# A change to a kernel

A Trainium2 kernel in Tile. Each change is traced through the code before it is run; then its result is given, and at the end why.

## The inputs

From the reference program:

~~~python
D_MODEL = 1024
BATCH = 1
SEQ = 1024
DEPTH = 2
HEAD_DIM = 128
EPS = 1e-6
ROPE_THETA = 500000.0
ROT_DIM = HEAD_DIM // 4
N_MEM = 256
MEM_HEADS = 4
DIL_GROUPS = ((128, 1), (512, 4), (2048, 16))
A_HEADS = 4
POOL_SIZES = (2, 4, 8, 16)
POOL_CH = 128
CHUNK = 128
C_GROUPS = 8
C_CH = 128
A_WIDTH = A_HEADS * HEAD_DIM
B_WIDTH = len(POOL_SIZES) * POOL_CH
C_WIDTH = C_GROUPS * C_CH
M_WIDTH = MEM_HEADS * HEAD_DIM
EVEN_MIX = A_WIDTH + B_WIDTH + M_WIDTH
ODD_MIX = C_WIDTH + M_WIDTH
A_QK_WIDTH = 2 * len(DIL_GROUPS) * A_WIDTH
EVEN_IN = A_QK_WIDTH + A_WIDTH + B_WIDTH + M_WIDTH + EVEN_MIX
ODD_IN = 2 * C_WIDTH + M_WIDTH + ODD_MIX
N_EVEN = (DEPTH + 1) // 2
N_ODD = DEPTH // 2
kernel_name = "hybrid_dilated_pool_gmlp_trunk"
_first_inputs = setup_inputs
_narrow_inputs = setup_inputs
~~~

The reference program's inputs, by name, type and shape:

~~~text
x: float32 [1, 1024, 1024]
mem: float32 [1, 256, 1024]
positions: int32 [1, 1024]
g_mem: float32 [1024]
even_norm_g: float32 [1, 1024]
even_w_in: float32 [1, 1024, 6144]
even_w_pool: float32 [1, 4, 128, 128]
even_pool_scale: float32 [1, 512]
even_w_mem_kv: float32 [1, 1024, 1024]
even_w_out: float32 [1, 1536, 1024]
odd_norm_g: float32 [1, 1024]
odd_w_in: float32 [1, 1024, 4096]
odd_ln_g: float32 [1, 1024]
odd_ln_b: float32 [1, 1024]
odd_w_s: float32 [1, 8, 128, 128]
odd_b_s: float32 [1, 8, 128]
odd_w_mem_kv: float32 [1, 1024, 1024]
odd_w_out: float32 [1, 1536, 1024]
final_norm_g: float32 [1024]
~~~

## The kernel

This version passes the check below. Parts that the changes do not touch are left out, as marked.

~~~python
from contextlib import ExitStack
from itertools import chain
import concourse.bass as bass
import concourse.tile as tile
from concourse import mybir
from concourse._compat import with_exitstack
F32 = mybir.dt.float32
F32R = mybir.dt.float32r
BF = mybir.dt.bfloat16
I32 = mybir.dt.int32
AF = mybir.ActivationFunctionType
OP = mybir.AluOpType
AX = mybir.AxisListType
EPS = 1e-6
SCALE = 128.0 ** -0.5
NEG = -1e36
PI = 3.141592653589793
MAGIC = 12582912.0
BIG = MAGIC * 1024.0
INV2PI_DIGITS = 159154943091895335768883763372514362034459645740456448747667344
KMIN = -3.0e38
W2 = 10
UB = 4
OY = 16
# ... lines 25 to 31 stand in the diff
    out, at = [], 14
    for _ in range(n):
        q = int(x * 2 ** at)
        out.append(float(Fraction(q, 2 ** at)))
        x -= Fraction(q, 2 ** at)
        at += 12
    return out
@with_exitstack
def trunk(ctx, tc, A):
    nc = tc.nc
    PS = bass.MemoryType.PSUM
    V, S, G, T, D = nc.vector, nc.scalar, nc.gpsimd, nc.tensor, nc.sync
    def pool(name, side="left"):
        st = ExitStack()
        return st, st.enter_context(tc.tile_pool(name=name, bufs=1, side=side, reuse_waits="tile"))
    fix = ctx.enter_context(tc.tile_pool(name="fix", bufs=1))
    psum = ctx.enter_context(tc.tile_pool(name="psum", bufs=1, space=PS))
    dram = ctx.enter_context(tc.tile_pool(name="dram", bufs=1, space=bass.MemoryType.DRAM))
    def bank(tag):
        return psum.tile([128, 512], F32, name=tag, tag=tag, bufs=dict(pj=4, s=2, tr=1, pv=1)[tag])
    def dt(name, shape):
        return dram.tile(shape, F32, name=name)
    mkv_d = dt("mkv_d", [2, 128, 2, 1024])
    v_d = dt("v_d", [1024, 512])
    qk_d = dt("qk_d", [6, 4, 128, 1024])
    num_d = dt("num_d", [4, 2, 128, 1024])
    st1_d = dt("st1_d", [2, 4, 1024])
    st2_d = dt("st2_d", [2, 4, 1024])
# ... lines 60 to 65 left out
    def at(t, off, ap):
        return bass.AP(tensor=t.tensor, offset=t.offset + off, ap=ap)
    ident = fix.tile([128, 128], F32, name="ident")
# ... lines 69 to 75 left out
    fix_r = ctx.enter_context(tc.tile_pool(name="fix_r", bufs=1, side="right", reuse_waits="tile"))
# ... lines 77 to 86 left out
    def split(raw, hi, lo, e=V):
        S.activation(hi, raw, AF.Copy)
        e.tensor_tensor(lo, raw, hi.bitcast(F32), op=OP.subtract)
    def w2(raw, e=V):
        hi = fix.tile([128, 4, 128], F32R, name="wh", tag="w2", bufs=W2)
        lo = fix.tile([128, 4, 128], F32R, name="wl", tag="w2", bufs=W2)
# ... lines 93 to 106 left out
    def prep_steps(i):
# ... lines 108 to 115 left out
        s3 = t()
        V.tensor_tensor(s3, a11, a21, op=OP.subtract)
        yield
        o[7] = w2(s3)
        s1 = t()
        V.tensor_tensor(s1, a21, a22, op=OP.add)
        s2 = t()
        V.tensor_tensor(s2, s1, a11, op=OP.subtract)
        yield
        o[6] = w2(s2)
        yield
        o[4] = w2(a22)
        yield
        o[5] = w2(s1)
        s4 = t()
        V.tensor_tensor(s4, a12, s2, op=OP.subtract)
        yield
        o[2] = w2(a12)
        yield
        o[3] = w2(s4)
    WC = [8]
# ... lines 137 to 142 left out
    sub, add = OP.subtract, OP.add
    def out_pieces(l, w, h):
        for j in range(6):
            for c in range(2):
                src = [at(w, h[q][j] * 131072 + c * 256, [[1024, 128], [512, 2], [1, 256]]) for q in range(2)]
                dst = at(wt_d, ((l * 6 + j) * 128) * 2048 + c * 256, [[2048, 128], [512, 4], [1, 256]])
                yield src, dst, ((3, 3, 1, sub), (1, 1, 0, sub), (0, 3, 0, add), (2, 2, 0, sub))
    def v_pieces(w):
        for c in range(2):
            for q in range(4):
                src = [at(w, h * 524288 + c * 131072 + q * 256, [[1024, 128], [262144, 2], [1, 256]]) for h in range(2)]
                dst = at(ws_d, c * 524288 + q * 256, [[4096, 128], [1024, 4], [1, 256]])
                yield src, dst, ((3, 2, 3, add), (2, 0, 2, sub), (0, 3, 0, sub), (1, 1, 0, sub))
    def sums_of(p, pieces):
        prev = None
        for src, dst, f in chain(pieces, ((None, None, None),)):
# ... lines 159 to 162 left out
                    D.dma_start(t[:, 2 * q:2 * q + 2, :], src[q])
            yield
            if prev:
                tt, dd, ff = prev
                for n, (o, x, y, op) in enumerate(ff):
                    V.tensor_tensor(tt[:, o, :], tt[:, x, :], tt[:, y, :], op=op)
                    if n == 1:
                        yield
                D.dma_start(dd, tt)
# ... lines 172 to 177 stand in the diff
        assert seq[i][0] is src and seq[i][1] == idx
        for _ in prep_steps(i):
            pass
        o = ops.pop(i)
        nxt = prep_steps(i + 1)
        def step():
# ... lines 184 to 189 stand in the diff
        u = lambda nm: up[0].tile([128, 512], F32, name=nm, tag="u", bufs=UB)
# ... lines 191 to 196 stand in the diff
        a, b, e = bank("pj"), bank("pj"), bank("pj")
        prod(a, 1, B11, True)
        m1 = u("m1")
        S.activation(m1, a, AF.Copy)
        step()
        prod(b, 7, TX[1], True)
        m7 = u("m7")
        S.activation(m7, b, AF.Copy)
        step()
        prod(a, 6, TX[0], False)
        u2 = u("u2")
        V.tensor_tensor(u2, a, m7, op=OP.add)
        step()
        prod(e, 4, TX[2], True)
        d, f = dst(1, 0)
        V.tensor_tensor(d, f(e), f(u2), op=OP.add)
        step()
        prod(a, 5, T1, False)
        d, f = dst(1, 1)
        V.tensor_tensor(d, f(a), f(m7), op=OP.add)
        step()
        raw_pair(i + 2)
        prod(b, 2, B21, True)
        d, f = dst(0, 0)
        V.tensor_tensor(d, f(b), f(m1), op=OP.add)
        step()
        prod(a, 3, B22, False)
        d, f = dst(0, 1)
        S.activation(d, f(a), AF.Copy)
        for _ in nxt:
            pass
    up = [None]
    def pair_tiles(p, src, idx, tag, bufs, permuted=False):
        xs = [p.tile([128, 1024], F32, name="X", tag=tag, bufs=bufs) for _ in range(2)]
        def dst(blk, half):
            if permuted:
                d = xs[blk].rearrange("p (r q) -> p r q", r=4)[:, :, half * 128:half * 128 + 128]
                return d, lambda t: t.rearrange("p (q r) -> p r q", r=4)
            return xs[blk][:, half * 512:(half + 1) * 512], lambda t: t
        pair(src, idx, dst)
        return xs
    def open_T(p):
        tt = {j: (p.tile([128, 4, 512], F32R, name=f"t{j}h"), p.tile([128, 4, 512], F32R, name=f"t{j}l")) for j in (1, 0, 2)}
        txs[0] = [tt[j] for j in range(3)]
    def make_T(p):
        w = lambda nm: p.tile([128, 512], F32, name=nm, tag="tt", bufs=6)
        B = lambda kh, th: [x[kh][:, :, th * 512:th * 512 + 512].bitcast(F32) for x in (hTh, hTl)]
        b11, b12, b21, b22 = B(0, 0), B(0, 1), B(1, 0), B(1, 1)
        sub, add = OP.subtract, OP.add
        t1s = []
        place = lambda k: split(t1s[k], hTh[0][:, k, 512:], hTl[0][:, k, 512:])
        for k in range(4):
# ... lines 249 to 253 left out
            t1s.append(t1)
# ... lines 255 to 260 left out
            for j, x in ((1, w12), (0, w22), (2, w21)):
                split(x, txs[0][j][0][:, k, :], txs[0][j][1][:, k, :])
        return place
    def make_T2(p):
        w = lambda nm: p.tile([128, 512], F32, name=nm, tag="tt", bufs=3)
        B = lambda kh, th: [x[kh][:, :, th * 512:th * 512 + 512].bitcast(F32) for x in (hTh, hTl)]
        b11, b12, b21, b22 = B(0, 0), B(0, 1), B(1, 0), B(1, 1)
        sub, add = OP.subtract, OP.add
        t2s = [p.tile([128, 512], F32, name="t2", tag="tk", bufs=4) for k in range(4)]
        for k in range(4):
# ... lines 271 to 275 left out
            split(w11, hTh[0][:, k, 512:], hTl[0][:, k, 512:])
            V.tensor_tensor(t2, t2, w11, op=sub)
            split(t2, txs[0][0][0][:, k, :], txs[0][0][1][:, k, :])
        yield
        for k in range(4):
# ... lines 281 to 283 left out
            split(w11, txs[0][1][0][:, k, :], txs[0][1][1][:, k, :])
        yield
        for k in range(4):
# ... lines 287 to 289 left out
            split(w21, txs[0][2][0][:, k, :], txs[0][2][1][:, k, :])
    def rms_rstd(p, x, junk):
        ss = p.tile([128, 1], F32, name="ss", tag="ss", bufs=4)
        S.activation(junk, x, AF.Square, accum_out=ss)
        rs = p.tile([128, 1], F32, name="rs", tag="rs", bufs=4)
        V.tensor_scalar(ss, ss, 1.0 / 1024.0, EPS, op0=OP.mult, op1=OP.add)
        G.tensor_tensor(rs, ss, nhalf[:, 0:1], op=OP.pow)
        return rs
    def rms_part(p, x, junk):
        ss = p.tile([128, 1], F32, name="sp", tag="sp", bufs=4)
        S.activation(junk, x, AF.Square, accum_out=ss)
        V.tensor_scalar(ss, ss, 1.0 / 1024.0, EPS, op0=OP.mult, op1=OP.add)
        return ss
    def rms_join(p, x, junk, part):
        ss = p.tile([128, 1], F32, name="ss", tag="ss", bufs=4)
        S.activation(junk, x, AF.Square, accum_out=ss)
        rs = p.tile([128, 1], F32, name="rs", tag="rs", bufs=4)
        V.scalar_tensor_tensor(ss, ss, 1.0 / 1024.0, part, op0=OP.mult, op1=OP.add)
        G.tensor_tensor(rs, ss, nhalf[:, 0:1], op=OP.pow)
        return rs
    def norm_T(*a):
        for _ in norm_steps(*a):
            pass
    def norm_steps(p, x, gb, hT_hi, hT_lo, t, part=None, h=None):
# ... lines 314 to 316 left out
        V.scalar_tensor_tensor(h, x, rs, gb, op0=OP.mult, op1=OP.mult)
        yield
        for kk in range(2):
            pt = bank("s" if kk == 0 else ("tr", "pv")[t % 2])
            for k in range(4):
                T.transpose(pt[:, k * 128:(k + 1) * 128], h[:, (kk * 4 + k) * 128:(kk * 4 + k + 1) * 128], ident)
# ... lines 323 to 325 left out
            S.activation(oh, p3, AF.Copy)
            V.tensor_tensor(ol, p3, oh.bitcast(F32), op=OP.subtract)
    def chunk(p, src, e=V):
# ... lines 329 to 333 left out
        lo = p.tile([128, 1024], F32R, name="wcl", tag="wc", bufs=WC[0])
        split(raw, hi, lo, e)
        return [[x[:, c * 512:(c + 1) * 512] for c in range(2)] for x in (hi, lo)]
    def tok512(ps, hi_src, lo_src, chunks, t):
        ts = slice(t * 128, (t + 1) * 128)
        for k in range(8):
            wh, wl = chunks[k // 2]
            c = k % 2
            hi, lo = hi_src[k // 4][:, k % 4, ts], lo_src[k // 4][:, k % 4, ts]
            T.matmul(ps, hi, wh[c], start=(k == 0), stop=False)
            T.matmul(ps, hi, wl[c], start=False, stop=False)
# ... lines 345 to 391 stand in the diff
               [(1, 0, 2), (1, 1, 2), (2, 0, 2), (2, 1, 2)],
               [(0, 0, 2), (0, 1, 2), (0, 0, 3), (0, 1, 3)],
               [(1, 0, 3), (1, 1, 3), (2, 0, 3), (2, 1, 3)]]
    B23 = [0, 2, 3, 5]
    B1 = [(1, 0), (1, 2), (4, 0), (4, 2)]
    qkp = []
    for b in batches:
# ... lines 399 to 405 stand in the diff
    for n, i in A1B:
        plan(A["we"], (base[n] + i, base[n] + i + 1))
    for i in (0, 2):
        plan(A["wo"], (8 + i, 9 + i))
        plan(A["wo"], (20 + i, 21 + i))
    for g in range(0, 8, 2):
        plan(A["wo"], (g, g + 1))
        plan(A["wo"], (12 + g, 13 + g))
    WC[0] = 4
    s0, p0 = pool("p0")
    sx, xn = pool("xn", "right")
    sm, pm = pool("pm", "right")
# ... lines 418 to 421 left out
    for t in range(2):
        m = xn.tile([128, 1024], F32, name="xt", tag="xt", bufs=3)
        D.dma_start(m, A["mem"][t * 128:(t + 1) * 128, :])
        mem_t.append(m)
        if t == 0:
            D.dma_start(gb, bcast(A["g_mem"], 1024))
            D.dma_start(ident, A["ident"])
# ... lines 429 to 436 left out
    def m_w(raw):
        o = []
        for c in range(2):
            hi = p0.tile([128, 4, 128], F32R, name="mwh", tag="mw", bufs=MW)
            lo = p0.tile([128, 4, 128], F32R, name="mwl", tag="mw", bufs=MW)
            f = "p k c -> p (k c)"
            split(raw[:, c * 512:(c + 1) * 512], hi.rearrange(f), lo.rearrange(f))
            o.append((hi, lo))
# ... lines 445 to 448 left out
    def rope_angles():
        C = inv2pi_pieces(5)
        sw = [fix.tile([128, 512], F32, name="sw", tag="sw", bufs=3) for _ in range(3)]
# ... lines 452 to 464 left out
        V.tensor_tensor(a2, ang, a1f, op=OP.subtract)
        V.tensor_scalar(fr, a1f, C[4], None, op0=OP.mult)
# ... lines 467 to 482 left out
        S.activation(sn, fr, AF.Sin, scale=2 * PI)
        V.tensor_scalar(tt, fr, -1.0, None, op0=OP.mult)
        V.tensor_tensor(tt, tt, fr, op=OP.max)
        S.activation(cs, tt, AF.Sin, scale=-2 * PI, bias=halfpi)
    def mem_kv(l):
        for h in range(4):
            o = m_w(m_raw(A["kv1k" if l == 0 else "kv2k"][h]))
            ps = bank("pj")
            for k in range(8):
                hi, lo = o[k // 4]
# ... lines 493 to 532 left out
    for _ in prep_steps(0):
# ... lines 534 to 541 left out
    def rope_tables():
        sn, cs = sncs[:, 0, :], sncs[:, 1, :]
        for kind, src, dst, dstB in (("c", cs, Ct, CtB), ("s", sn, St, StB)):
            ex = pq.tile([128, 8, 4, 2, 16], F32, name="ex", tag="rope", bufs=3)
            s3 = src.rearrange("p (t f) -> p t f", t=8)
# ... lines 547 to 560 left out
        for dst, dstB in ((Ct, CtB), (St, StB)):
            V.tensor_copy(dstB.rearrange("p (r q) -> p r q", r=4), dst.rearrange("p (q r) -> p r q", r=4))
            yield
    def project_batch(bi, between=None):
        bo = batches[bi][0][0] != 0
        tiles = []
        for half in range(2):
            if half and between:
                side[0] = between()
            tiles += pair_tiles(pq, A["we"], qkp[bi * 2 + half], "X", 6, permuted=bo)
        g = pq.tile([128, 1024], F32, name="rg", tag="rope", bufs=3)
        for i, x in enumerate(tiles):
            D.dma_start(g[i * 32:(i + 1) * 32, :], x[96:128, :])
            D.dma_start(qk_d[bi, i, 0:96, :], x[0:96, :])
        return rotate(bi, g, CtB if bo else Ct, StB if bo else St)
    def rotate(bi, g, C, S_):
        w = pq.tile([128, 1024], F32, name="rw", tag="rope", bufs=3)
        yield
        yield
        V.stream_shuffle(w, g, [(i + 16) % 32 for i in range(32)])
        yield
        V.tensor_tensor(g, g, C, op=OP.mult)
        yield
        V.tensor_tensor(w, w, S_, op=OP.mult)
        yield
        V.tensor_tensor(g, g, w, op=OP.add)
        for i in range(4):
            D.dma_start(qk_d[bi, i, 96:128, :], g[i * 32:(i + 1) * 32, :])
    sums = sums_of(pq, chain(v_pieces(A["wov"]), out_pieces(0, A["woute"], H1)))
    for bi in range(6):
        side[1] = project_batch(bi, rope_tables if bi == 0 else None)
        if bi == 0:
            for _ in side[0]:
                pass
        side[0] = sums
    for x in side:
        for _ in x:
            pass
    sq.close()
    sb, pb = pool("pb")
    sat, pat = pool("pat", "right")
    msk = pat.tile([128, 768], BF, name="msk")
    D.dma_start(msk, A["mask23"])
    msk1 = pat.tile([128, 256], BF, name="msk1")
    D.dma_start(msk1, A["mask1"])
    icnt = pat.tile([128, 4, 16], F32, name="icnt")
    D.dma_start(icnt, A["icnt"])
    def softmax_tile(P, sl, mask, st, i):
        V.tensor_tensor_reduce(out=P, in0=sl, in1=mask, scale=1.0, scalar=KMIN, op0=OP.add, op1=OP.max,
                               accum_out=st[:, 0, i:i + 1])
        nm = pat.tile([128, 1], F32, name="nm", tag="nm", bufs=4)
        V.tensor_scalar(nm, st[:, 0, i:i + 1], -SCALE, None, op0=OP.mult)
        S.activation(P, P, AF.Exp, bias=nm, scale=SCALE, accum_out=st[:, 1, i:i + 1])
    def stats_out(st, d, h):
        tr = bank("tr")
        T.transpose(tr[:16, :128], st.rearrange("p a b -> p (a b)"), ident)
        row = pat.tile([16, 128], F32, name="row", tag="row", bufs=1)
        V.tensor_copy(row, tr[:16, :128])
# ... lines 619 to 708 stand in the diff
        t = p.tile([128, 1024], F32, name="gt", tag=tag, bufs=bufs)
        S.activation(t, z, AF.Tanh, scale=0.5)
        V.scalar_tensor_tensor(t, t, 1.0, z, op0=OP.add, op1=OP.mult)
        return t
    def y_out(p, l, r, o, z):
        t = gate(p, z, "t", 2)
        V.scalar_tensor_tensor(o, o, 0.5, t, op0=OP.mult, op1=OP.mult)
        D.dma_start(y_d[l][r], o)
# ... lines 717 to 725 stand in the diff
        c = pat.tile([16, 1024], F32, name="cw", tag="sl", bufs=2)
        r1 = c[:, :256].rearrange("p (a t) -> p a t", a=2)
        r2 = c[:, 256:512].rearrange("p (a r q) -> p a r q", a=2, r=4)
        w = c[:, 512:].rearrange("p (b r q) -> p b r q", b=4, r=4)
        D.dma_start(r1, at(st1_d, h0 * 1024, [[128, 16], [4096, 2], [1, 128]]))
        for a in range(2):
# ... lines 732 to 800 stand in the diff
        lo = p.tile([128, 512], F32R, name=tag + "l", tag=tag, bufs=n)
        split(src, hi, lo)
        return hi, lo
    def half_raw(src):
        raw = fix.tile([128, 1024], F32, name="raw", tag="raw", bufs=3)
        D.dma_start(raw[:, :512], src)
        return raw[:, :512]
    def out_first(p, w, h):
        return [to_ops(p, "ow", OW, half_raw(w[h[0][j], :, :512])) for j in range(6)]
    def out_proj(l, w, pw, first, h, x_src, g, sink, ahead=None):
# ... lines 811 to 813 left out
        y4 = [fix.tile([128, 4, 1024], F32, name="y4", tag="hT", bufs=4) for _ in range(3)]
# ... lines 815 to 817 left out
        sub, add = OP.subtract, OP.add
# ... lines 819 to 822 left out
        def prep(p, j):
            if p == 1:
                return yop(half_raw(yd[h[0][j], :, 512:])), first[j]
            if p == 7:
                D.dma_start(yt[j], yd[h[0][j]])
                s3 = fix.tile([128, 512], F32, name="sw", tag="sw", bufs=3)
                V.tensor_tensor(s3, q11[j], q21[j], op=sub)
                return yop(s3), wop(wsum(j, 3))
# ... lines 831 to 843 left out
        def mm(ps, i, op, start, stop):
            (yh, yl), (wh, wl) = op
            c = slice(i * 128, i * 128 + 128)
            T.matmul(ps, yh[:, c], wh, start=start, stop=False, skip_group_check=True)
            T.matmul(ps, yh[:, c], wl, start=False, stop=False, skip_group_check=True)
            T.matmul(ps, yl[:, c], wh, start=False, stop=stop, skip_group_check=True)
        a = [bank("pj") for _ in range(4)]
# ... lines 851 to 856 left out
        lo, hi = slice(0, 512), slice(512, 1024)
        order = (1, 7, 6, 2, 5, 4, 3)
        into = {1: ((0, lo),), 7: ((4, hi), (4, lo)), 6: ((4, lo),), 2: ((0, lo),), 5: ((4, hi),), 4: ((4, lo),)}
        ops = [prep(1, j) for j in range(6)]
        pf = gb = None
        for n, p in enumerate(order):
            b = a if p in (1, 6, 5, 3) else [bank(k) for k in ("s", "s", "tr", "pv")]
            nxt = []
            if p == 3:
                if ahead:
                    ahead()
                parts = [rms_part(pf, x[i][:, lo], m_tmp()) for i in range(4)]
                for i in range(4):
# ... lines 870 to 872 left out
                    late.append(sink(pf, gb, 4 + i, x[i], parts[i]))
                    next(late[-1], None)
                    for g_ in (late[i], late[4] if i == 2 else None):
                        for _ in g_ or ():
                            pass
                break
            for j in range(6):
                nxt.append(prep(order[n + 1], j))
# ... lines 881 to 893 left out
            if p == 4:
                late = [sink(pf, gb, i, x[4 + i], None) for i in range(4)]
                for g_ in late:
                    next(g_, None)
            ops = nxt
        sf.close()
        sxo.close()
        so.close()
# ... lines 902 to 908 stand in the diff
        D.dma_start(x1_d[t * 128:(t + 1) * 128, :], x)
        h = fix.tile([128, 1024], F32, name="raw", tag="raw", bufs=3) if t > 4 else None
        yield from norm_steps(p, x, gb, hTh, hTl, t, part, h)
    HB[0] = 5
    v_first = []
    def v_op(src):
        hi = fix.tile([128, 512], F32R, name="wvh", tag="w2", bufs=W2)
        lo = fix.tile([128, 512], F32R, name="wvl", tag="w2", bufs=W2)
        split(src, hi, lo)
        return hi, lo
    def v_ahead():
        for c in range(2):
            raw = load_raw(A["wov"][c])
            for q in range(2):
                v_first.append(v_op(raw[:, q * 512:(q + 1) * 512]))
    late_T = out_proj(0, A["woute"], pw, first, H1, A["x"], A["g_odd"], sink_mid, v_ahead)
    sw_.close()
    sln, pln = pool("pln", "right")
# ... lines 927 to 932 left out
    stt, ptt = pool("ptt2", "right")
    svv, pvv = pool("pvv", "right")
    def v_proj():
        rows = {}
        add = OP.add
        def wv(src):
            raw = pvv.tile([128, 1024], F32, name="vs", tag="vs", bufs=5)
# ... lines 940 to 950 left out
        a = [bank("pj") for _ in range(4)]
# ... lines 952 to 955 left out
        def out(i, tb, half, src, m=None):
            t = i + 4 * tb
            vt = pa.tile([128, 512], F32, name="vt", tag="u", bufs=UB)
            if m is None:
                S.activation(vt, src, AF.Copy)
            else:
                V.tensor_tensor(vt, src, m, op=add)
            V.bn_stats(lnst[:, t, half, :], vt)
            D.dma_start(v2_d[t * 128:(t + 1) * 128, half * 512:(half + 1) * 512], vt)
        order = (1, 2, 3, 5, 6, 7, 4)
        mk = make_T2(ptt)
        ops = v_first
        for n, p in enumerate(order):
            b = [bank(k) for k in ("s", "s", "tr", "pv")] if p in (3, 5) else a
            nxt = []
            for j in range(4):
# ... lines 972 to 974 left out
                for i in range(4):
                    c = slice(i * 128, i * 128 + 128)
                    xh, xl = rhs[p][j][0][:, c], rhs[p][j][1][:, c]
                    first = j == 0 and p in (1, 3, 5, 6)
# ... lines 979 to 996 left out
            if n == 0:
                for g_ in late_T:
                    for _ in g_:
                        pass
            if n in (1, 3, 4):
                next(mk, None)
# ... lines 1003 to 1005 left out
        for _ in prep_steps(cur[0]):
            pass
    v_proj()
    svv.close()
    stt.close()
    sb, pb = pool("pb2")
    sr, pr_ = pool("pr2", "right")
# ... lines 1013 to 1017 left out
    def spatial():
        lh2 = pb.tile([2, 8, 128], F32, name="lh2", tag="t", bufs=2)
        rh2 = pb.tile([2, 8, 128], F32, name="rh2", tag="t", bufs=2)
# ... lines 1021 to 1024 left out
        G.affine_select(out=wsT, in_=wsT, compare_op=OP.is_ge, fill=0.0, base=0, pattern=[[0, 8], [1, 128]],
                        channel_multiplier=-1)
        yield
# ... lines 1028 to 1031 left out
        V.scalar_tensor_tensor(lr[:, 1], mvv[:, :, 0], -1.0, lr[:, 0], op0=OP.mult, op1=OP.mult)
        yield
        for a in range(2):
            pr = bank("pv")
            T.matmul(pr[:1, :], ones, wsT[:, a * 4:a * 4 + 4, :].rearrange("p g t -> p (g t)"), start=True, stop=True)
            V.tensor_copy(rh2[0:1, a * 4:a * 4 + 4, :].rearrange("p g t -> p (g t)"), pr[:1, :])
            yield
        for a in range(2):
            pr = bank("pv")
            for g in range(4):
                T.matmul(pr[:, g * 128:(g + 1) * 128], lh2[:, a * 4 + g, :], rh2[:, a * 4 + g, :], start=True, stop=True)
            V.tensor_copy(Bg[:, a * 4:a * 4 + 4, :].rearrange("p g t -> p (g t)"), pr)
            yield
    st_, pmm = pool("pmm", "right")
# ... lines 1046 to 1053 stand in the diff
    def mixed(g, out):
        vgs = []
        for q in range(2):
            vg = pc_.tile([128, 8, 128], F32, name="vg", tag="vg", bufs=2)
            D.dma_start(vg, at(v2_d, (g + q) * 128, [[1024, 128], [128 * 1024, 8], [1, 128]]))
            vgs.append(vg)
        yield
        for q, vg in enumerate(vgs):
            for n in range(8):
                V.tensor_scalar(vg[:, n, :], vg[:, n, :], lr[:, 0, n:n + 1], lr[:, 1, n:n + 1], op0=OP.mult, op1=OP.add)
            mx = pc_.tile([128, 8, 128], F32, name="mx", tag="mx", bufs=2)
            out.append(mx.rearrange("p n t -> p (n t)"))
            yield
            for a in range(2):
                pm_ = bank(("s", "s", "tr", "pv")[q * 2 + a])
                for n in range(4):
                    T.matmul(pm_[:, n * 128:(n + 1) * 128], vg[:, a * 4 + n, :], wsT[:, g + q, :], start=True, stop=True)
                V.scalar_tensor_tensor(mx[:, a * 4:a * 4 + 4, :], pm_.rearrange("p (n t) -> p n t", n=4),
                                       smalls[:, 4 + g + q:5 + g + q], Bg[:, g + q:g + q + 1, :].to_broadcast([128, 4, 128]),
                                       op0=OP.mult, op1=OP.add)
                yield
    spre, ppre = pool("ppre", "right")
    side[0] = sums_of(ppre, out_pieces(1, A["wouto"], H2))
    mx = []
    side[1] = mixed(0, mx)
    next(side[1])
    for g in range(0, 8, 2):
        us = pair_tiles(pb, A["wo"], (g, g + 1), "X", 4)
        for _ in side[1]:
            pass
        for q in range(2):
            V.tensor_tensor(us[q], us[q], mx[q], op=OP.mult)
        if g < 6:
            mx = []
            side[1] = mixed(g + 2, mx)
            next(side[1])
        if g == 6:
            for _ in side[0]:
                pass
            spre.close()
            sc.close()
            sr.close()
            sln.close()
            sw_, pw = pool("ow1", "right")
            first = out_first(pw, A["wouto"], H2)
        for q, z in enumerate(pair_tiles(pb, A["wo"], (12 + g, 13 + g), "X", 4)):
            y_out(pb, 1, g + q, us[q], z)
    sb.close()
    sa.close()
    def sink_out(p, gb, t, x, part):
        h = p.tile([128, 1024], F32, name="h", tag="h", bufs=2)
        rs = rms_rstd(p, x, h) if part is None else rms_join(p, x[:, 512:], h[:, 512:], part)
        for c in ((slice(0, 1024),) if part is None else (slice(0, 512), slice(512, 1024))):
            V.scalar_tensor_tensor(x[:, c], x[:, c], rs, gb[:, c], op0=OP.mult, op1=OP.mult)
# ... lines 1108 to 1111 left out
def _layout(inp):
# ... lines 1113 to 1156 left out
    for hf in range(2):
        off = qq + 128 * hf - np.arange(128 * hf + 128)[None, :]
# ... lines 1159 to 1174 left out
~~~

## The check

Each version is built for the chip and then run in the instruction-level simulator with its race detector on. The run must end, and the outputs must be finite and agree with the reference within bounds. A version can fail by a data race, a semaphore race, a deadlock, NaN or inf, wrong values, a read of memory that it has not written, or a refusal by the build. The simulator fills memory that was never written with NaN and refuses most reads of bytes that still belong to an earlier tile. Tile gives a tile its slot at its first write; tiles of one tag take their slots in the order in which the code first writes them, while other ready work may be reordered; a deadlock over slots is found when the kernel is built.

## Change 1, to the kernel above

~~~diff
--- before.py
+++ after.py
@@ -25,7 +25,7 @@
 OW = 14
 MR = 6
 MW = 16
-TASKS = "A0 X0 P0 B0 Z0 X2 A1 B1 W0 P2 B2 A2 A3 C0 Z2 Y0 Q0 B3 W2 S0 M0 N0 Q2 M2 C2 N2 Y2".split()
+PAIRS = "X0 Z0 X2 Z2 Y0 Q0 N0 Q2 N2 Y2".split()
 def inv2pi_pieces(n):
     from fractions import Fraction
     x = Fraction(INV2PI_DIGITS, 10 ** 63)
@@ -172,6 +172,23 @@
                 yield
             prev = (t, dst, f)
     side = [iter(()), iter(())]
+    units, flying, dense = [], [], [False]
+    def turn():
+        for g in list(flying):
+            try:
+                next(g)
+            except StopIteration:
+                flying.remove(g)
+        if units:
+            g = units.pop(0)()
+            next(g)
+            flying.append(g)
+    def land():
+        while units or flying:
+            turn()
+    def drain(n):
+        for _ in side[n]:
+            pass
     def pair(src, idx, dst):
         i = cur[0]
         cur[0] += 1
@@ -184,6 +201,7 @@
             next(nxt, None)
             for x in side:
                 next(x, None)
+            turn()
         quad = lambda kk, c: [(hTh[kk][:, k, c:c + 512], hTl[kk][:, k, c:c + 512]) for k in range(4)]
         B11, T1, B21, B22 = quad(0, 0), quad(0, 512), quad(1, 0), quad(1, 512)
         TX = [[(x[:, k, :], y[:, k, :]) for k in range(4)] for x, y in txs[0]]
@@ -191,6 +209,8 @@
         def prod(ps, p, B, start):
             hi, lo = o[p]
             for k in range(4):
+                if k == 2 and dense[0]:
+                    turn()
                 for w, m in ((hi, B[k][0]), (hi, B[k][1]), (lo, B[k][0])):
                     T.matmul(ps, w[:, k, :], m, start=(start and k == 0 and w is hi and m is B[k][0]),
                              stop=(k == 3 and w is lo), skip_group_check=True)
@@ -345,47 +365,59 @@
             T.matmul(ps, lo, wh[c], start=False, stop=(k == 7))
     def bcast(ap, n, off=0):
         return bass.AP(tensor=ap.tensor, offset=ap.offset + off, ap=[[0, 128], [1, n]])
-    def mem_attention(p, l, h, qm, dst):
-        kv = p.tile([128, 512], F32, name="kv", tag="vs", bufs=2)
-        mk, mv = kv[:, :256], kv[:, 256:].rearrange("p (b c) -> p b c", b=2)
-        D.dma_start(mk, mkv_d[l, :, 0, h * 256:(h + 1) * 256])
-        D.dma_start(mv, at(mkv_d, l * 262144 + 1024 + h * 128, [[2048, 128], [512, 2], [1, 128]]))
+    def mem_units(p, l, h, qm):
+        d = {}
         def two(tag, n, src):
             x = [p.tile([128, 512], F32R, name=tag + c, tag=tag, bufs=n) for c in "hl"]
             split(src, x[0], x[1])
             return x
-        kvp = two("kvs", 4, kv)
-        for half in range(2):
-            qs = two("qs", 2, qm[:, half * 512:(half + 1) * 512])
-            pv = bank("pv")
-            for pr in range(2):
-                sp = bank("s")
-                s3 = sp.rearrange("p (a k) -> p a k", a=2)
-                t0 = pr * 2
-                for a in range(2):
-                    for n, (i, j) in enumerate(((1, 0), (0, 0), (0, 1))):
-                        T.matmul(s3[:, a, :], qs[i][:, (t0 + a) * 128:(t0 + a + 1) * 128], kvp[j][:, :256],
-                                 start=n == 0, stop=n == 2)
-                st = p.tile([128, 6], F32, name="mst", tag="mst", bufs=4)
-                V.reduce_max(st[:, 0:2], s3, axis=AX.X)
-                V.tensor_scalar(st[:, 0:2], st[:, 0:2], -SCALE, None, op0=OP.mult)
-                P = p.tile([128, 2, 256], F32, name="P", tag="P", bufs=3)
-                for a in range(2):
-                    S.activation(P[:, a, :], s3[:, a, :], AF.Exp, bias=st[:, a:a + 1], scale=SCALE,
-                                 accum_out=st[:, 2 + a:3 + a])
-                V.reciprocal(st[:, 4:6], st[:, 2:4])
-                tr = bank("tr")
-                t3 = tr.rearrange("p (k a c) -> p k a c", k=2, a=2)
-                for a in range(2):
-                    V.tensor_scalar(P[:, a, :], P[:, a, :], st[:, 4 + a:5 + a], None, op0=OP.mult)
-                    for kb in range(2):
-                        T.transpose(t3[:, kb, a, :], P[:, a, kb * 128:(kb + 1) * 128], ident)
-                PT = two("PTs", 4, tr)
+        def unit(half, pr):
+            cols = slice(half * 512, (half + 1) * 512)
+            if half + pr == 0:
+                kv = p.tile([128, 512], F32, name="kv", tag="vs", bufs=2)
+                D.dma_start(kv[:, :256], mkv_d[l, :, 0, h * 256:(h + 1) * 256])
+                D.dma_start(kv[:, 256:].rearrange("p (b c) -> p b c", b=2),
+                            at(mkv_d, l * 262144 + 1024 + h * 128, [[2048, 128], [512, 2], [1, 128]]))
+            yield
+            if half + pr == 0:
+                d["kv"] = two("kvs", 4, kv)
+            if pr == 0:
+                d["q"] = two("qs", 2, qm[:, cols])
+            kvp, qs = d["kv"], d["q"]
+            sp = bank("s")
+            s3 = sp.rearrange("p (a k) -> p a k", a=2)
+            for a in range(2):
+                for n, (i, j) in enumerate(((1, 0), (0, 0), (0, 1))):
+                    T.matmul(s3[:, a, :], qs[i][:, (pr * 2 + a) * 128:(pr * 2 + a + 1) * 128], kvp[j][:, :256],
+                             start=n == 0, stop=n == 2)
+            st = p.tile([128, 6], F32, name="mst", tag="mst", bufs=4)
+            V.reduce_max(st[:, 0:2], s3, axis=AX.X)
+            V.tensor_scalar(st[:, 0:2], st[:, 0:2], -SCALE, None, op0=OP.mult)
+            P = p.tile([128, 2, 256], F32, name="P", tag="P", bufs=3)
+            for a in range(2):
+                S.activation(P[:, a, :], s3[:, a, :], AF.Exp, bias=st[:, a:a + 1], scale=SCALE,
+                             accum_out=st[:, 2 + a:3 + a])
+            V.reciprocal(st[:, 4:6], st[:, 2:4])
+            for a in range(2):
+                V.tensor_scalar(P[:, a, :], P[:, a, :], st[:, 4 + a:5 + a], None, op0=OP.mult)
+            yield
+            tr = bank("tr")
+            t3 = tr.rearrange("p (k a c) -> p k a c", k=2, a=2)
+            for a in range(2):
                 for kb in range(2):
-                    for n, (i, j) in enumerate(((0, 1), (0, 0), (1, 0))):
-                        T.matmul(pv[:, pr * 256:(pr + 1) * 256], kvp[i][:, 256 + kb * 128:384 + kb * 128],
-                                 PT[j][:, kb * 256:(kb + 1) * 256], start=(kb == 0 and n == 0), stop=(kb == 1 and n == 2))
-            S.activation(dst[:, half * 512:(half + 1) * 512], pv, AF.Copy)
+                    T.transpose(t3[:, kb, a, :], P[:, a, kb * 128:(kb + 1) * 128], ident)
+            PT = two("PTs", 4, tr)
+            yield
+            if pr == 0:
+                d["pv"] = bank("pv")
+            pv = d["pv"]
+            for kb in range(2):
+                for n, (i, j) in enumerate(((0, 1), (0, 0), (1, 0))):
+                    T.matmul(pv[:, pr * 256:(pr + 1) * 256], kvp[i][:, 256 + kb * 128:384 + kb * 128],
+                             PT[j][:, kb * 256:(kb + 1) * 256], start=(kb == 0 and n == 0), stop=(kb == 1 and n == 2))
+            if pr == 1:
+                S.activation(qm[:, cols], pv, AF.Copy)
+        return [lambda half=half, pr=pr: unit(half, pr) for half in range(2) for pr in range(2)]
     batches = [[(1, 0, 0), (1, 1, 0), (2, 0, 0), (2, 1, 0)],
                [(0, 0, 0), (0, 1, 0), (0, 0, 1), (0, 1, 1)],
                [(1, 0, 1), (1, 1, 1), (2, 0, 1), (2, 1, 1)],
@@ -399,7 +431,7 @@
         bl = [(g * 2 + s) * 4 + h for g, s, h in b]
         qkp += [(bl[0], bl[1]), (bl[2], bl[3])]
     XB, QM, ZA, ZB, ZM = 24, 28, 32, 36, 40
-    A1B = [(dict(X="xb", Z="zb", Y="za", Q="qm", N="zm")[t[0]], int(t[1:])) for t in TASKS if t[0] in "XZYQN"]
+    A1B = [(dict(X="xb", Z="zb", Y="za", Q="qm", N="zm")[t[0]], int(t[1:])) for t in PAIRS]
     base = dict(xb=XB, qm=QM, za=ZA, zb=ZB, zm=ZM)
     for q in qkp:
         plan(A["we"], q)
@@ -619,90 +651,114 @@
         for a in range(2):
             D.dma_start(at(d, a * 4096 + h * 1024, [[128, 8], [1, 128]]), row[a * 8:(a + 1) * 8, :])
     def att23(h):
-        st = pat.tile([128, 2, 8], F32, name="st", tag="st", bufs=2)
-        for rp in range(2):
-            pv = bank("pv")
-            for r2 in range(2):
-                r = rp * 2 + r2
-                sl = pat.tile([128, 4, 256], F32, name="sl", tag="sl", bufs=2)
-                D.dma_start(sl, at(qk_d, B23[h] * 524288 + r * 256, [[1024, 128], [131072, 4], [1, 256]]))
-                vb = pat.tile([128, 2, 128], F32, name="vb", tag="vs", bufs=2)
-                D.dma_start(vb, at(v_d, r * 512 + h * 128, [[2048, 128], [262144, 2], [1, 128]]))
-                tr = bank("tr")
-                for hf in range(2):
-                    sp = bank("s")
-                    hs = slice(hf * 128, hf * 128 + 128)
-                    w = hf * 128 + 128
-                    for g in range(2):
-                        T.matmul(sp[:, g * w:g * w + w], sl[:, 2 * g, hs], sl[:, 2 * g + 1, :w], start=True, stop=True)
-                    P = pat.tile([128, 512], F32, name="P", tag="P", bufs=3)[:, :2 * w]
-                    softmax_tile(P, sp[:, :2 * w], msk[:, hf * 256:hf * 256 + 2 * w], st, r * 2 + hf)
-                    V.tensor_tensor(P[:, :w], P[:, :w], P[:, w:], op=OP.add)
-                    for kb in range(hf + 1):
-                        T.transpose(tr[:, (hf + kb) * 128:(hf + kb) * 128 + 128], P[:, kb * 128:(kb + 1) * 128], ident)
-                PT = pat.tile([128, 384], F32, name="PT", tag="PT", bufs=2)
-                (V.tensor_copy if r2 else S.copy)(PT, tr[:, :384])
-                o = pv[:, r2 * 256:(r2 + 1) * 256]
-                T.matmul(o, vb[:, 0, :], PT[:, :256], start=True, stop=False, skip_group_check=True)
-                T.matmul(o[:, 128:], vb[:, 1, :], PT[:, 256:], start=False, stop=True, skip_group_check=True)
-            n = pat.tile([128, 512], F32, name="n", tag="n2", bufs=2)
-            S.activation(n, pv, AF.Copy)
-            D.dma_start(num_d[h, 1, :, rp * 512:(rp + 1) * 512], n)
-        stats_out(st, st2_d, h)
+        d = {}
+        def unit(r):
+            r2 = r % 2
+            sl = pat.tile([128, 4, 256], F32, name="sl", tag="sl", bufs=2)
+            D.dma_start(sl, at(qk_d, B23[h] * 524288 + r * 256, [[1024, 128], [131072, 4], [1, 256]]))
+            yield
+            if r == 0:
+                d["st"] = pat.tile([128, 2, 8], F32, name="st", tag="st", bufs=2)
+            vb = pat.tile([128, 2, 128], F32, name="vb", tag="vs", bufs=2)
+            D.dma_start(vb, at(v_d, r * 512 + h * 128, [[2048, 128], [262144, 2], [1, 128]]))
+            Ps = []
+            for hf in range(2):
+                sp = bank("s")
+                hs = slice(hf * 128, hf * 128 + 128)
+                w = hf * 128 + 128
+                for g in range(2):
+                    T.matmul(sp[:, g * w:g * w + w], sl[:, 2 * g, hs], sl[:, 2 * g + 1, :w], start=True, stop=True)
+                P = pat.tile([128, 512], F32, name="P", tag="P", bufs=3)[:, :2 * w]
+                softmax_tile(P, sp[:, :2 * w], msk[:, hf * 256:hf * 256 + 2 * w], d["st"], r * 2 + hf)
+                V.tensor_tensor(P[:, :w], P[:, :w], P[:, w:], op=OP.add)
+                Ps.append(P)
+            yield
+            tr = bank("tr")
+            for hf in range(2):
+                for kb in range(hf + 1):
+                    T.transpose(tr[:, (hf + kb) * 128:(hf + kb) * 128 + 128], Ps[hf][:, kb * 128:(kb + 1) * 128], ident)
+            PT = pat.tile([128, 384], F32, name="PT", tag="PT", bufs=2)
+            (V.tensor_copy if r2 else S.copy)(PT, tr[:, :384])
+            yield
+            if r2 == 0:
+                d["pv"] = bank("pv")
+            o = d["pv"][:, r2 * 256:(r2 + 1) * 256]
+            T.matmul(o, vb[:, 0, :], PT[:, :256], start=True, stop=False, skip_group_check=True)
+            T.matmul(o[:, 128:], vb[:, 1, :], PT[:, 256:], start=False, stop=True, skip_group_check=True)
+            if r2 == 1:
+                n = pat.tile([128, 512], F32, name="n", tag="n2", bufs=2)
+                S.activation(n, d["pv"], AF.Copy)
+                D.dma_start(num_d[h, 1, :, (r - 1) * 256:(r + 1) * 256], n)
+            if r == 3:
+                stats_out(d["st"], st2_d, h)
+        return [lambda r=r: unit(r) for r in range(4)]
     def att1(h):
-        st = pat.tile([128, 2, 8], F32, name="st", tag="st", bufs=2)
         b, i0 = B1[h]
-        for tp in range(2):
-            pv = bank("pv")
-            for u in range(2):
-                t0 = tp * 4 + u * 2
-                first = t0 == 0
-                sl = pat.tile([128, 2, 384], F32, name="sl", tag="sl", bufs=2)
-                vs = pat.tile([128, 3, 128], F32, name="vs", tag="vs", bufs=2)
-                c = 128 if first else 0
-                off = (t0 - 1) * 128 + c
-                D.dma_start(sl[:, :, c:], at(qk_d, (b * 4 + i0) * 131072 + off, [[1024, 128], [131072, 2], [1, 384 - c]]))
-                D.dma_start(vs[:, c // 128:, :], at(v_d, off * 512 + h * 128, [[512, 128], [65536, 3 - c // 128], [1, 128]]))
-                tr = bank("tr")
-                sp = bank("s")
-                t4 = tr.rearrange("p (a k c) -> p a k c", k=2, a=2)
-                for a in range(2):
-                    lo = 128 if t0 + a == 0 else 0
-                    s = sp[:, a * 256 + lo:a * 256 + 256]
-                    T.matmul(s, sl[:, 0, 128 + a * 128:256 + a * 128], sl[:, 1, a * 128 + lo:a * 128 + 256], start=True, stop=True)
-                    P = pat.tile([128, 256], F32, name="P", tag="P", bufs=3)
-                    softmax_tile(P[:, lo:], s, msk1[:, lo:], st, t0 + a)
-                    for kb in range(lo // 128, 2):
-                        T.transpose(t4[:, a, kb, :], P[:, kb * 128:(kb + 1) * 128], ident)
-                lo = 128 if first else 0
-                PT = pat.tile([128, 512], F32, name="PT", tag="PT", bufs=2)
-                (V.tensor_copy if u else S.copy)(PT[:, lo:], tr[:, lo:])
-                p4 = PT.rearrange("p (a k c) -> p a k c", a=2, k=2)
-                for a in range(2):
-                    o = pv[:, (u * 2 + a) * 128:(u * 2 + a + 1) * 128]
-                    kbs = [kb for kb in range(2) if t0 + a - 1 + kb >= 0]
-                    for kb in kbs:
-                        T.matmul(o, vs[:, a + kb, :], p4[:, a, kb, :], start=(kb == kbs[0]), stop=(kb == 1))
-            n = pat.tile([128, 512], F32, name="n", tag="n2", bufs=2)
-            S.activation(n, pv, AF.Copy)
-            D.dma_start(num_d[h, 0, :, tp * 512:(tp + 1) * 512], n)
-        stats_out(st, st1_d, h)
+        d = {}
+        def unit(tp, u):
+            t0 = tp * 4 + u * 2
+            first = t0 == 0
+            c = 128 if first else 0
+            off = (t0 - 1) * 128 + c
+            sl = pat.tile([128, 2, 384], F32, name="sl", tag="sl", bufs=2)
+            D.dma_start(sl[:, :, c:], at(qk_d, (b * 4 + i0) * 131072 + off, [[1024, 128], [131072, 2], [1, 384 - c]]))
+            yield
+            if first:
+                d["st"] = pat.tile([128, 2, 8], F32, name="st", tag="st", bufs=2)
+            vs = pat.tile([128, 3, 128], F32, name="vs", tag="vs", bufs=2)
+            D.dma_start(vs[:, c // 128:, :], at(v_d, off * 512 + h * 128, [[512, 128], [65536, 3 - c // 128], [1, 128]]))
+            sp = bank("s")
+            Ps = []
+            for a in range(2):
+                lo = 128 if t0 + a == 0 else 0
+                s = sp[:, a * 256 + lo:a * 256 + 256]
+                T.matmul(s, sl[:, 0, 128 + a * 128:256 + a * 128], sl[:, 1, a * 128 + lo:a * 128 + 256], start=True, stop=True)
+                P = pat.tile([128, 256], F32, name="P", tag="P", bufs=3)
+                softmax_tile(P[:, lo:], s, msk1[:, lo:], d["st"], t0 + a)
+                Ps.append(P)
+            yield
+            tr = bank("tr")
+            t4 = tr.rearrange("p (a k c) -> p a k c", k=2, a=2)
+            for a in range(2):
+                for kb in range(1 if t0 + a == 0 else 0, 2):
+                    T.transpose(t4[:, a, kb, :], Ps[a][:, kb * 128:(kb + 1) * 128], ident)
+            PT = pat.tile([128, 512], F32, name="PT", tag="PT", bufs=2)
+            (V.tensor_copy if u else S.copy)(PT[:, c:], tr[:, c:])
+            yield
+            if u == 0:
+                d["pv"] = bank("pv")
+            p4 = PT.rearrange("p (a k c) -> p a k c", a=2, k=2)
+            for a in range(2):
+                o = d["pv"][:, (u * 2 + a) * 128:(u * 2 + a + 1) * 128]
+                kbs = [kb for kb in range(2) if t0 + a - 1 + kb >= 0]
+                for kb in kbs:
+                    T.matmul(o, vs[:, a + kb, :], p4[:, a, kb, :], start=(kb == kbs[0]), stop=(kb == 1))
+            if u == 1:
+                n = pat.tile([128, 512], F32, name="n", tag="n2", bufs=2)
+                S.activation(n, d["pv"], AF.Copy)
+                D.dma_start(num_d[h, 0, :, tp * 512:(tp + 1) * 512], n)
+            if t0 == 6:
+                stats_out(d["st"], st1_d, h)
+        return [lambda tp=tp, u=u: unit(tp, u) for tp in range(2) for u in range(2)]
     def pool_branch(g, xb, dst):
         w = 2 << g
+        wp = pat.tile([128, 128], F32, name="wp", tag="wp", bufs=1)
+        D.dma_start(wp, A["w_pool"][:, g, :])
         cur_, sh = xb, 1
         for i in range(g + 1):
             nxt = pb.tile([128, 1024], F32, name="ps", tag="t", bufs=2)
             V.tensor_tensor(nxt[:, sh:], cur_[:, sh:], cur_[:, :1024 - sh], op=OP.add)
             S.activation(nxt[:, :sh], cur_[:, :sh], AF.Copy)
             cur_, sh = nxt, sh * 2
+            if i % 2:
+                yield
         e = pat.tile([128, 16], F32, name="pe", tag="pe", bufs=2)
         V.tensor_tensor(e, cur_[:, 0:16], icnt[:, g, :], op=OP.mult)
         V.scalar_tensor_tensor(cur_[:, 16:], cur_[:, 16:], 1.0 / w, xb[:, 16:], op0=OP.mult, op1=OP.subtract)
         V.tensor_tensor(cur_[:, 0:16], e, xb[:, 0:16], op=OP.subtract)
-        wp = pat.tile([128, 128], F32, name="wp", tag="vs", bufs=2)
-        D.dma_start(wp, A["w_pool"][:, g, :])
+        yield
         for half in range(2):
-            pv = bank(("pv", "tr")[half])
+            pv = bank("s")
             T.matmul(pv, wp, cur_[:, half * 512:half * 512 + 512], start=True, stop=True)
             S.activation(dst[:, half * 512:(half + 1) * 512], pv, AF.Copy, scale=smalls[:, g:g + 1])
     def gate(p, z, tag, bufs):
@@ -717,9 +773,6 @@
     def e_pair(n, i):
         idx = base[n] + i
         return pair_tiles(pb, A["we"], (idx, idx + 1), "X", 4)
-    def z_pair(n, i, o):
-        for q, z in enumerate(e_pair(n, i)):
-            y_out(pb, 0, base[n] - ZA + i + q, o[q], z)
     def t_tile():
         return pb.tile([128, 1024], F32, name="ct", tag="t", bufs=2)
     def weights(h0):
@@ -732,69 +785,82 @@
             for h in range(2):
                 D.dma_start(r2[h * 8:(h + 1) * 8, a], at(st2_d, a * 4096 + (h0 + h) * 1024, [[32, 8], [256, 4], [1, 32]]))
         rq = lambda x: x.rearrange("p (q r) -> p r q", r=4)
+        yield
+        yield
         V.tensor_tensor(w[:, 0], rq(r1[:, 0]), r2[:, 0], op=OP.max)
         V.tensor_tensor(w[:, 1], rq(r1[:, 0]), w[:, 0], op=OP.subtract)
         V.tensor_tensor(w[:, 2], r2[:, 0], w[:, 0], op=OP.subtract)
         S.activation(w[:, 1:3], w[:, 1:3], AF.Exp, scale=SCALE)
+        yield
         V.tensor_tensor(w[:, 0], w[:, 1], rq(r1[:, 1]), op=OP.mult)
         V.tensor_tensor(w[:, 3], w[:, 2], r2[:, 1], op=OP.mult)
         V.tensor_tensor(w[:, 0], w[:, 0], w[:, 3], op=OP.add)
+        yield
         V.reciprocal(w[:, 0], w[:, 0])
         for a in range(2):
             V.tensor_tensor(rq(r1[:, a]), w[:, 1 + a], w[:, 0], op=OP.mult)
         D.dma_start(at(rr_d, h0 * 1024, [[128, 16], [4096, 2], [1, 128]]), r1)
-    def mix(h0):
-        o = [pb.tile([128, 1024], F32, name="O", tag="O", bufs=2) for _ in range(2)]
+        yield
+    def mix(h0, o):
+        o += [pb.tile([128, 1024], F32, name="O", tag="O", bufs=2) for _ in range(2)]
         nat = lambda x: x.rearrange("p (q r) -> p q r", r=4)
         for q in range(2):
             h = h0 + q
             t = t_tile()
             D.dma_start(o[q], num_d[h, 0])
             D.dma_start(t, bcast(rr_d, 1024, h * 1024))
+            yield
             V.tensor_tensor(o[q], o[q], t, op=OP.mult)
             n, t = t_tile(), t_tile()
             D.dma_start(n, num_d[h, 1])
             D.dma_start(t, bcast(rr_d, 1024, 4096 + h * 1024))
+            yield
             V.tensor_tensor(nat(t), nat(t), n.rearrange("p (r q) -> p q r", r=4), op=OP.mult)
+            yield
             V.tensor_tensor(o[q], o[q], t, op=OP.add)
-        return o
     def pools(i, xb):
         for q in range(2):
-            pool_branch(i + q, xb[q], xb[q])
-    def mems(p, l, i, qm):
-        for q in range(2):
-            mem_attention(p, l, i + q, qm[q], qm[q])
-    kept = {}
-    def run(task):
-        nonlocal sat, pat
-        k, i = task[0], int(task[1:])
-        if k == "A":
-            att1(i)
-        if k == "B":
-            att23(i)
-        if k == "X":
-            kept["x", i] = e_pair("xb", i)
-        if k == "P":
-            pools(i, kept["x", i])
-        if k == "Z":
-            z_pair("zb", i, kept["x", i])
-        if k == "W":
-            weights(i)
-        if k == "C":
-            kept["o", i] = mix(i)
-        if k == "Y":
-            z_pair("za", i, kept["o", i])
-        if k == "S":
-            sat.close()
-            sat, pat = pool("pat1", "right")
-        if k == "Q":
-            kept["q", i] = e_pair("qm", i)
-        if k == "M":
-            mems(pat, 0, i, kept["q", i])
-        if k == "N":
-            z_pair("zm", i, kept["q", i])
-    for task in TASKS[:-1]:
-        run(task)
+            yield from pool_branch(i + q, xb[q], xb[q])
+    def z_pair(n, i, o):
+        zs = e_pair(n, i)
+        land()
+        drain(0)
+        drain(1)
+        for q, z in enumerate(zs):
+            y_out(pb, 0, base[n] - ZA + i + q, o[q], z)
+    for h in range(4):
+        units += att1(h) + att23(h)
+    o0, o2 = [], []
+    xb = e_pair("xb", 0)
+    side[0] = pools(0, xb)
+    zs = e_pair("zb", 0)
+    drain(0)
+    for q, z in enumerate(zs):
+        y_out(pb, 0, base["zb"] - ZA + q, xb[q], z)
+    xb = e_pair("xb", 2)
+    side[0] = pools(2, xb)
+    side[1] = chain(weights(0), mix(0, o0))
+    zs = e_pair("zb", 2)
+    drain(0)
+    for q, z in enumerate(zs):
+        y_out(pb, 0, base["zb"] - ZA + 2 + q, xb[q], z)
+    z_pair("za", 0, o0)
+    side[1] = weights(2)
+    qm = e_pair("qm", 0)
+    drain(1)
+    sat.close()
+    sat, pat = pool("pat1", "right")
+    dense[0] = True
+    for i in (0, 2):
+        units += mem_units(pat, 0, i, qm[0]) + mem_units(pat, 0, i + 1, qm[1])
+        z_pair("zm", i, qm)
+        if i == 0:
+            dense[0] = False
+            side[1] = mix(2, o2)
+            qm = e_pair("qm", 2)
+            drain(1)
+            dense[0] = True
+    dense[0] = False
     sat.close()
     def to_ops(p, tag, n, src):
         hi = p.tile([128, 512], F32R, name=tag + "h", tag=tag, bufs=n)
@@ -902,7 +968,7 @@
         return late[5:]
     sw_, pw = pool("ow0", "right")
     first = out_first(pw, A["woute"], H1)
-    run(TASKS[-1])
+    z_pair("za", 2, o2)
     sb.close()
     sa.close()
     def sink_mid(p, gb, t, x, part):
@@ -1046,8 +1112,13 @@
     side[0] = spatial()
     for i in (0, 2):
         qm = pair_tiles(pb, A["wo"], (8 + i, 9 + i), "X", 4)
-        mems(pmm, 1, i, qm)
-        for q, z in enumerate(pair_tiles(pb, A["wo"], (20 + i, 21 + i), "X", 4)):
+        drain(0)
+        units += mem_units(pmm, 1, i, qm[0]) + mem_units(pmm, 1, i + 1, qm[1])
+        dense[0] = True
+        zs = pair_tiles(pb, A["wo"], (20 + i, 21 + i), "X", 4)
+        land()
+        dense[0] = False
+        for q, z in enumerate(zs):
             y_out(pb, 1, 8 + i + q, qm[q], z)
     st_.close()
     sc, pc_ = pool("pc", "right")
~~~

### Trace

1. The hunks, in order.
   - `TASKS` becomes `PAIRS`, which feeds `A1B`.
   - `units`, `flying`, `dense`, `turn`, `land` and `drain` are added. `step()` ends with `turn()`, and `prod` may call `turn()` at k == 2.
   - `mem_attention` becomes `mem_units`: tags vs, kvs, qs, mst, P, PTs and banks s, tr, pv.
   - `att23` and `att1` become lists of four units each: tags sl, vs, st, P, PT, n2; DRAM num_d, st1_d, st2_d.
   - `pool_branch` yields, uses bank s and has its own tag wp.
   - `weights`, `mix` and `pools` become generators: tags sl, O, t; DRAM st1_d, st2_d, rr_d.
   - The task loop becomes straight code; the last `za` pair and the second layer's memory attention follow the same scheme.

2. Plan order. `PAIRS` gives X0 Z0 X2 Z2 Y0 Q0 N0 Q2 N2 Y2. The calls are xb 0, zb 0, xb 2, zb 2, za 0, qm 0, zm 0, qm 2, zm 2, then za 2 after `out_first`. These agree, so `assert seq[i][0] is src and seq[i][1] == idx` holds for them.

3. Pipeline of units. `turn()` first advances everything in `flying`, oldest first, then starts one new unit. An attention unit has three yields, hence four stages. Unit k runs stage 0 at turn k, stage 1 at k+1, stage 2 at k+2 and stage 3 at k+3.
   - Turn 0: unit 0 stage 0.
   - Turn 3: unit 0 stage 3, unit 1 stage 2, unit 2 stage 1, unit 3 stage 0.

4. Do the slots of the attention tags suffice?
   - sl (2): unit T-1 reads its tile at turn T, just before unit T's is written.
   - vs (2): written in stage 1, read in stage 3. Unit T-3 reads before unit T-1 writes, so two are live.
   - P (3): the two tiles of unit T-2 are read by its transposes before unit T-1 writes two more.
   - PT (2): one turn of life.
   - st (2): `att1(0)` writes at turn 1 and is read at turn 6; the third st is first written at turn 9.

   All of these close by count.

5. PSUM. pv has one bank. It is taken in stage 3 of an even unit and evacuated in stage 3 of the next unit, one turn later. `pool_branch` no longer takes pv or tr, so nothing comes between. tr is taken in stage 2 and copied to PT in the same stage; `stats_out` takes and copies it within stage 3. Two accumulation groups in pv use disjoint columns one after another. In `att23` a `start=True` over 256 columns is followed by the accumulation into its upper half before the next start; the Trainium skill's PSUM page says a `first_mm` clears bits but not data, so finished columns survive.

6. Is tag t (2 slots) deadlocked by `pools(2)` beside `mix(0)`? `pair` has six `step()` lines: after m1, m7, u2, dst(1,0), dst(1,1) and dst(0,0). In zb 2, `pools(2)` goes:
   - step 1: g=2, i = 0, 1
   - step 2: i = 2 and the edge work
   - step 3: tail, then g=3, i = 0, 1
   - step 4: i = 2, 3
   - step 5: edge work
   - step 6: tail

   `weights(0)` has five yields, taking steps 1 to 5, and `mix(0)` starts at step 6 on `side[1]`, after `side[0]` has finished in that step. So the two never hold t together. The gates then alternate in the other slot while one `mix` tile stays live. That suspicion closes.

7. Does `weights` hold sl too long? Its tile `c` keeps one of two slots through zb 2's steps while units use the other. Each new sl follows the matmuls that read the previous one, and slots come from a free pool, so units proceed through the second slot.

8. Who writes the statistics before `weights(0)` reads them? At its first `next`, before any yield, `weights(0)` issues `D.dma_start(r1, at(st1_d, ...))` for heads 0 and 1, and `D.dma_start(r2[h * 8:(h + 1) * 8, a], at(st2_d, a * 4096 + (h0 + h) * 1024, ...))` for h = 0, 1. The writers are the `stats_out` calls in stage 3 of each head's last unit. The list is `units += att1(h) + att23(h)`:
   - `att1(0)`: units 0 to 3
   - `att23(0)`: 4 to 7
   - `att1(1)`: 8 to 11
   - `att23(1)`: 12 to 15

   The writes fall at turns 6, 10, 14 and 18.

9. Which turn is reached? `dense[0]` is False, so a pair gives six turns. xb 0 runs turns 0 to 5, zb 0 runs 6 to 11, xb 2 runs 12 to 17. `drain` calls no turn. `side[1] = chain(weights(0), mix(0, o0))` is set next, and zb 2 begins. Its first step runs `for x in side: next(x, None)` and only then `turn()`, which is turn 18.
   - `weights(0)` therefore traces its loads after turn 17.
   - `att23(1)` unit r = 3 reaches `if r == 3: stats_out(d["st"], st2_d, h)` at turn 18, just after.

   st1_d of heads 0 and 1 and st2_d of head 0 are in place; st2_d of head 1 is not, at offsets 1024..2047 and 5120..6143.

10. Can anything order that write first? Dependencies are taken from traced order. The read of head 1's bytes finds no earlier writer, and the later `stats_out` store becomes a write after read, held behind the load. An earlier write under another name is not visible: `st2_d = dt("st2_d", [2, 4, 1024])` is its own DRAM tile, and the printed writer is `stats_out` alone. The old code ran A1 and B1 completely before W0, an order that went with the removed task list. So 4 KiB × 2 of DRAM are read before they are written, on every schedule.

11. What follows from it: the bytes are NaN fill. If the simulator lets the load through, they enter r2 rows 8 to 15, then `V.tensor_tensor(w[:, 0], ..., op=OP.max)`, the Exp, the weights in rr_d, and head 1's mix.

12. Remaining places. `weights(2)` follows `land()` in za 0, so all 32 units are finished. rr_d is written before `mix` reads it. In `mem_units`, kvs (4) holds two heads, qs (2) turns over after the second score stage, and qm columns are overwritten only after both splits of that half. `pat` is rebound before mem units run. The last `z_pair` finds empty queues. `drain(0)` finishes `spatial` before layer 2's units take pv.

13. Forecast: the fault is step 9, certain and one turn too early. It is met as a read of never-written DRAM, with NaN as its consequence if the simulator lets the load through.

Verdict before the run: it reads memory that it has not written, or goes out of bounds (chance of passing: 6 in 100).

### Result

The version produced NaN or inf.

~~~text
NonfiniteError: st2_d_68 has 1024 nan elements, 100%
~~~

## Trying a fix

Step 9 already found this fault. `st2_d_68` is the tensor of step 8's second load, and 1024 elements is 8 × 4 × 32, one head's slice in `weights(0)`. The 100% fits head 1, whose writer is only traced at turn 18. The load must be traced after that turn; a leading `yield` supplies this.

~~~diff
--- before.py
+++ after.py
@@ -777,4 +777,5 @@
         return pb.tile([128, 1024], F32, name="ct", tag="t", bufs=2)
     def weights(h0):
+        yield
         c = pat.tile([16, 1024], F32, name="cw", tag="sl", bufs=2)
         r1 = c[:, :256].rearrange("p (a t) -> p a t", a=2)
~~~

Step 1 of zb 2 now only starts the generator, turn 18 stores head 1's statistics, and step 2 loads them. The `sl` tile `c` then meets one live unit tile, so both slots suffice. `mix(0)` moves to the first step of za 0 and `drain(1)` finishes it before `o0` is used; `weights(2)` is drained before `sat.close()`. The remaining risk is a second fault in the mem units or slots that the first one hid. Chance of passing: 83 in 100.

The patched version passed the check.

The pass confirms that tracing the loads after turn 18 cures the fault; the patched version was not run on a chip. The patch gives up the overlap of `mix(0)`'s first stage with zb 2, and delays `weights(2)`, which did not need it. The margin is a counted turn, not a stated condition. A `turn()` just before `side[1] = chain(weights(0), mix(0, o0))` would be another place. The pass shows no second fault.

## Why change 1 failed

The rule that decides the case is that Tile takes dependencies from traced order: a load traced before a store to the same bytes never waits for it, and the store is held behind the load instead. Before the change, the task list protected these lines, since `B1` was traced completely before `W0`. A chip would be harmed too (not run): head 1 would be weighted with whatever DRAM held.

The trace in hindsight. Cause right: step 9 decided it. The recount agrees on six `step()` calls a pair, unit 15 at turn 15 + 3, and offsets 1024..2047 and 5120..6143.

The verdict's kind was not the one reported: it named an unwritten read, and the check reported NaN. Step 13 called it a "read of never-written DRAM, with NaN as its consequence"; the message reports NaN in `st2_d` itself, so it is the same event reported at its source.

The result bears out steps 8 to 10. Step 7's slot order rests on the builder's free pool; the patched version passes with the same tags and slot counts, with `c` first written one step later. No second fault was named, and none showed.

To carry over. When finished calls become staged generators advanced by a shared turn, count the turn of the last producer's store and compare it with the `next` in which a consumer traces its load of the same bytes, including which of the two runs first inside one step. The consumer's first `next` may come earlier, as in the patched version, if the load does not lie in it.
